# A change to a kernel

A Trainium2 kernel in raw Bass. Each change is traced through the code before it is run; then its result is given, and at the end why.

## The inputs

From the reference program:

~~~python
D_MODEL = 1024
BATCH = 1
SEQ = 1024
DEPTH = 1
N_MEM = 256
EPS = 1e-6
POOL_WINDOWS = (2, 4, 8, 16)
N_POOL_GROUPS = len(POOL_WINDOWS)
POOL_WIDTH = D_MODEL // 2
POOL_GC = POOL_WIDTH // N_POOL_GROUPS
FOX_HEADS = 8
FOX_DH = 64
FOX_WIDTH = FOX_HEADS * FOX_DH
Q_BLOCK = 128
GATE_WIDTH = 2 * D_MODEL
IN_SPLITS = (POOL_WIDTH, POOL_WIDTH + FOX_WIDTH, POOL_WIDTH + 2 * FOX_WIDTH,
             POOL_WIDTH + 3 * FOX_WIDTH, POOL_WIDTH + 3 * FOX_WIDTH + FOX_HEADS)
IN_COLS = POOL_WIDTH + 3 * FOX_WIDTH + FOX_HEADS + GATE_WIDTH
X_HEADS = 4
X_DH = 128
X_WIDTH = X_HEADS * X_DH
D_FF = ((8 * D_MODEL // 3 + 255) // 256) * 256
kernel_name = "hybrid_pool_fox_gated_block"
_drawn_inputs = setup_inputs
def setup_inputs(seed: int = 0) -> dict:
    key = jax.random.key(seed)
    ks = jax.random.split(key, 24)
    f32 = jnp.float32
    def nrm(k, shape, fan_in):
        return jax.random.normal(k, shape, f32) * (fan_in ** -0.5)
    def gain(k, shape):
        return 1.0 + 0.05 * jax.random.normal(k, shape, f32)
    L = DEPTH
    return {
        "x": jax.random.normal(ks[0], (BATCH, SEQ, D_MODEL), f32),
        "mem": jax.random.normal(ks[1], (BATCH, N_MEM, D_MODEL), f32),
        "norm_mix_g": gain(ks[2], (L, D_MODEL)),
        "w_in": nrm(ks[3], (L, D_MODEL, IN_COLS), D_MODEL),
        "b_forget": 3.0 + 0.5 * jax.random.normal(ks[4], (L, FOX_HEADS), f32),
        "b_gate": 0.02 * jax.random.normal(ks[5], (L, GATE_WIDTH), f32),
        "pool_w": nrm(ks[6], (L, N_POOL_GROUPS, POOL_GC, POOL_GC), POOL_GC),
        "pool_scale": gain(ks[7], (L, POOL_WIDTH)),
        "w_pool_out": nrm(ks[8], (L, POOL_WIDTH, D_MODEL), POOL_WIDTH),
        "w_fox_out": nrm(ks[9], (L, FOX_WIDTH, D_MODEL), FOX_WIDTH),
        "w_out": nrm(ks[10], (L, D_MODEL, D_MODEL), D_MODEL),
        "norm_x_g": gain(ks[11], (L, D_MODEL)),
        "norm_mem_g": gain(ks[12], (L, D_MODEL)),
        "w_xq": nrm(ks[13], (L, D_MODEL, X_WIDTH), D_MODEL),
        "w_xkv": nrm(ks[14], (L, D_MODEL, 2 * X_WIDTH), D_MODEL),
        "w_xo": nrm(ks[15], (L, X_WIDTH, D_MODEL), X_WIDTH),
        "norm_ffn_g": gain(ks[16], (L, D_MODEL)),
        "w_ffn_in": nrm(ks[17], (L, D_MODEL, 2 * D_FF), D_MODEL),
        "w_ffn_out": nrm(ks[18], (L, D_FF, D_MODEL), D_FF),
        "norm_final_g": gain(ks[19], (D_MODEL,)),
    }
def setup_inputs(seed=0):
    import zlib
    import numpy as np
    out = dict(_drawn_inputs(seed))
    spreads = {}
    factors = {'b_gate': 8.0, 'norm_x_g': 8.0, 'norm_mem_g': 7.502, 'norm_ffn_g': 8.0}
    for name, (base, spread) in spreads.items():
        noise = np.random.default_rng([zlib.crc32(name.encode()), seed]).standard_normal(out[name].shape)
        drawn = base * np.exp(spread * noise) if base else spread * noise
        out[name] = __import__('jax').numpy.asarray(drawn.astype(out[name].dtype))
    for name, factor in factors.items():
        out[name] = (out[name] * factor).astype(out[name].dtype)
    return out
~~~

## The kernel

This version passes the check below. Parts that the changes do not touch are left out, as marked.

~~~python
from contextlib import ExitStack
import concourse.bass as bass
from concourse import mybir
FP32 = mybir.dt.float32
F32R = mybir.dt.float32r
BF16 = mybir.dt.bfloat16
ALU = mybir.AluOpType
ACT = mybir.ActivationFunctionType
AX = mybir.AxisListType.X
P = 128
S = 1024
D = 1024
T = S // P
# ... lines 14 to 20 left out
HEADS, DH = 8, 64
PAIRS = HEADS // 2
FOX_W = HEADS * DH
# ... lines 24 to 32 left out
L_COLS = HEADS * S // P
# ... lines 34 to 37 left out
COL_F = COL_V + FOX_W
COL_G = COL_F + HEADS
C_PO = 0
C_FO = C_PO + 4
C_WO = C_FO + 4
C_XK = C_WO + 8
C_XV = C_XK + 4
C_XQ = C_XV + 4
C_XO = C_XQ + 4
C_FF = C_XO + 4
N_CHUNKS = C_FF
XT_MEM, XT_CROSS = 0, 2
XO_ORDER = [(t, n) for half in range(2) for n in range(2) for t in range(4 * half, 4 * half + 4)]
XO_ADDED = {tn: 2 * T + i + 1 for i, tn in enumerate(XO_ORDER)}
XO_OUT = {tn: 2 * (T - 1) + i + 1 for i, tn in enumerate(XO_ORDER)}
N_X, N_MEM, N_CROSS, N_FFN, N_OUT = 0, T, T + 2, 2 * T + 2, 3 * T + 2
OPS = ("B11", "B21", "B22", "T3", "T1", "T2", "T4")
P1, P2, P3, P7, P5, P6, P4 = range(7)
PAIRS_F = 2 * NJ
ORDER = ([(0, P1), (0, P2), (1, P1), (1, P2)] + [(0, q) for q in range(2, 7)] + [(1, q) for q in range(2, 7)]
         + [(g, q) for g in range(2, PAIRS_F) for q in range(7)])
NTH = {gq: n for n, gq in enumerate(ORDER)}
N_PROD = len(ORDER)
RING = 10
# ... lines 62 to 67 stand in the diff
SLOTS2 = 4
BANKS2 = ((2, 3, 4, 6), (0, 1, 5, 7))
T_AT = ("B11", "B22", "B12", "B12", "B11", "B12", "B21")
def evictions():
    at, n = {}, 0
    for g, q in ORDER:
        for what in {P2: ("C11",), P6: ("U2", "U3", "U4", "C22", "C12"), P4: ("C21",)}.get(q, ()):
            n += 1
            at[what, g] = n
    return at
EV = evictions()
EV2_OPS = (4, 4, 4, 20, 4, 8, 4)
EV2 = [sum(EV2_OPS[:i + 1]) for i in range(PROD2)]
EV2_TOKEN = [EV2[4] + 2 * (i + 1) for i in range(4)] + [EV2[5] + i + 1 for i in range(4)]
FREED = {P2: "C11", P3: "C12", P7: "U3", P5: "C22", P6: "U2", P4: "C21"}
NF = 16
PAIR_COL = ([COL_G + 2 * P * i for i in range(4)] + [COL_G + D, 0, 2 * P, COL_G + D + 2 * P, COL_G + D + 4 * P]
            + [COL_V, COL_V + 2 * P, COL_Q, COL_K, COL_Q + 2 * P, COL_K + 2 * P, COL_G + D + 6 * P])
GATE_OF = {0: 0, 1: 2, 2: 4, 3: 6, 4: 8, 7: 10, 8: 12, 15: 14}
U_PAIRS, V_PAIRS, QK0, QK_REST = (5, 6), (9, 10), (11, 12), (13, 14)
LAST_PAIR = NF - 1
STEADY = (P1, P2, P3, P6, P5, P7, P4)
EARLY = 4
STAGE = ([(g, q) for g in range(EARLY) for q in (P1, P2)]
         + [(0, P3), (0, P5), (0, P6), (0, P7), (1, P3), (1, P5), (1, P6), (0, P4), (1, P7), (1, P4)]
         + [(g, q) for g in (2, 3) for q in (P3, P6, P5, P7, P4)]
         + [(g, q) for g in range(EARLY, LAST_PAIR) for q in STEADY] + [(LAST_PAIR, q) for q in (P1, P2, P6)])
DEFER = (P7, P4, P5, P3)
ORDER1 = STAGE + [(LAST_PAIR, q) for q in DEFER]
# ... lines 97 to 100 left out
QUADS = ("C11", "C12", "C21", "C22")
# ... lines 102 to 124 left out
def front_counts():
    copied, summed, stored, signed = {}, {}, {}, {}
    nc_, ns_, ng_ = 0, 0, 0
    for n, (g, q) in enumerate(STAGE):
        for what in {P1: ("p1",), P6: ("u2",), P7: ("u3",)}.get(q, ()):
            nc_ += 1
            copied[what, g] = nc_
        for what in summed_at(g, q):
            ns_ += 1
            summed[what, g] = ns_
            if g in GATE_OF and g != LAST_PAIR and what in QUADS:
                ng_ += 1
                signed[what, g] = ng_
    for i in range(4):
        n = 0
        for g in range(NF):
            if g in GATE_OF or g in QK_REST or (g in QK0 and i >= 2):
                n += 1
                stored[i, g] = n
    return copied, summed, stored, signed
FX, FEV, FST, FSIG = front_counts()
def front_bank(g, q):
    if g < EARLY:
        return {P2: 4 + g % 2, P3: 4 + 2 * (g % 2), P5: 5 + 2 * (g % 2), P4: 4 + 2 * (g % 2)}.get(q, g)
    x, y, z, w = front_banks(g)
    return {P1: x, P6: x, P7: x, P2: y, P4: y, P3: z, P5: w}[q]
def front_banks(g):
    return (2, 3, 6, 7) if g % 2 else (0, 1, 4, 5)
# ... lines 153 to 158 stand in the diff
          w_fox_out, w_out, norm_x_g, norm_mem_g, w_xq, w_xkv, w_xo, norm_ffn_g, w_ffn_in,
          w_ffn_out, norm_final_g, out):
    x2, mem2, out2 = x[0], mem[0], out[0]
    w_in, w_out, w_xq, w_xkv, w_xo = w_in[0], w_out[0], w_xq[0], w_xkv[0], w_xo[0]
    w_pool_out, w_fox_out, pool_w = w_pool_out[0], w_fox_out[0], pool_w[0]
    w_ffn_in, w_ffn_out = w_ffn_in[0], w_ffn_out[0]
    gate_dram = nc.dram_tensor("gate_dram", [2 * KD, P, S], FP32).ap()
    qk_dram = nc.dram_tensor("qk_dram", [6, P, S], FP32).ap()
    d_dram = nc.dram_tensor("d_dram", [NG, P, S], FP32).ap()
    f_dram = nc.dram_tensor("f_dram", [2, HEADS, S], FP32).ap()
    negc_dram = nc.dram_tensor("negc_dram", [HEADS, S], FP32).ap()
    xr_dram = nc.dram_tensor("xr_dram", [T, P, D], FP32).ap()
    hs_dram = nc.dram_tensor("hs_dram", [NJ, P, 7, HALF], FP32).ap()
    ctx = ExitStack()
    with ctx:
        def keep(name, shape, dt=FP32):
            return ctx.enter_context(nc.sbuf_tensor(name, shape, dt))
        def place(name, kb, shape, dt=FP32):
            with ExitStack() as st:
                if kb:
                    st.enter_context(nc.sbuf_tensor(f"under_{name}", [P, int(kb * 256)], FP32))
                return st.enter_context(nc.sbuf_tensor(name, shape, dt))
        n_tiles = N_OUT + T
# ... lines 182 to 206 left out
        x_t = [place(f"x_t{i}", kb, [P, D]) for i, kb in enumerate((64, 68, 72, 76, 80, 84, 172, 156))]
# ... lines 208 to 210 left out
        h_hi = {q: place(f"h_hi_{q}", kb, [P, 4, HALF], F32R) for q, kb in front_kb.items()}
        h_lo = {q: place(f"h_lo_{q}", kb + 8, [P, 4, HALF], F32R) for q, kb in front_kb.items()}
# ... lines 213 to 218 left out
        p1_t, u2_t, u3_t = (place(f"{name}_t", kb, [P, HALF]) for name, kb in (("p1", 176), ("u2", 178), ("u3", 180)))
        f_raw = place("f_raw", 182, [P, 2 * KD, HEADS])
        f_w = place("f_w", 168, [P, 2 * KD, F_ROWS + HEADS], F32R)
        f_a, f_b, f_c, f_d, f_e = (place(f"f_{name}", 64 + 4 * i, [HEADS, S]) for i, name in enumerate("abcde"))
        l_a, l_b, l_c, l_d, l_e = (place(f"l_{name}", 84 + i / 4, [P, L_COLS]) for i, name in enumerate("abcde"))
        ones_row = place("ones_row", 136, [1, P])
        gain_row = place("gain_row", 144, [1, D])
        small_rows = place("small_rows", 138, [2 * KD + NG, P])
        u_sb = place("u_sb", 64, [P, NG, PAD + S])
        win = [place(f"win{i}", kb, [P, PAD + S]) for i, kb in enumerate((80.25, 160))]
        pooled = [place(f"pooled{i}", 164.25 + 4 * i, [P, S]) for i in range(2)]
        v_sb = place("v_sb", 64, [P, T, FOX_W])
        d_hi = place("d_hi", 0, [P, NG, S], F32R)
        d_lo = place("d_lo", 16, [P, NG, S], F32R)
        d_in_sb = place("d_in_sb", 16, [P, NG, S])
        pw_sb = place("pw_sb", 14, [P, NG, P])
        qk_first = place("qk_first", 148, [P, 2, HALF])
        qk_st = place("qk_st", 32, [P, 2, HALF])
        g_st = place("g_st", 36, [P, 2, HALF])
        za = [place(f"za{m}", kb, [P, S]) for m, kb in enumerate((40, 44, 48, 52, 56, 60, 32, 180))]
        q1 = [[place(f"q1_{i}{a}", (160, 88)[i] + 4 * a, [P, S], F32R) for a in range(2)] for i in range(2)]
        q2 = [[place(f"q2_{i}{a}", ((168, 172), (96, 176))[i][a], [P, S], F32R) for a in range(2)] for i in range(2)]
        k1 = [[place(f"k1_{i}{a}", (80, 100)[i] + 4 * a, [P, S], F32R) for a in range(2)] for i in range(2)]
# ... lines 242 to 247 stand in the diff
        o_hi = [place(f"o_hi{p}", kb, [P, S], F32R) for p, kb in enumerate(o_kb)]
        o_lo = [place(f"o_lo{p}", kb + 4, [P, S], F32R) for p, kb in enumerate(o_kb)]
        z_hi = place("z_hi", 96, [P, KD, S], F32R)
        z_lo = place("z_lo", 128, [P, KD, S], F32R)
        xr = place("xr", 64, [P, T, D])
        gain = place("gain", 168, [P, D])
        mem_in = place("mem_in", 24, [P, 2, D])
        xn_m = place("xn_m", 160, [P, 2, D])
        mt_hi = place("mt_hi", 32, [P, KD, MEM], F32R)
        mt_lo = place("mt_lo", 40, [P, KD, MEM], F32R)
        xk_hi = place("xk_hi", 0, [P, XH, MEM], F32R)
        xk_lo = place("xk_lo", 4, [P, XH, MEM], F32R)
        xv_hi = place("xv_hi", 8, [P, 2, XW], F32R)
        xv_lo = place("xv_lo", 12, [P, 2, XW], F32R)
        hx_hi = place("hx_hi", 96, [P, KD, S], F32R)
        hx_lo = place("hx_lo", 128, [P, KD, S], F32R)
        xn_x = [place(f"xn_x{i}", 160 + 4 * i, [P, D]) for i in range(2)]
        xq_hi = place("xq_hi", 16, [P, S], F32R)
        xq_lo = place("xq_lo", 20, [P, S], F32R)
        xp = place("xp", 24, [P, T, MEM])
        xo_hi = place("xo_hi", 32, [P, XH, S], F32R)
        xo_lo = place("xo_lo", 48, [P, XH, S], F32R)
        xpt_hi = place("xpt_hi", 160, [P, 2, HALF], F32R)
# ... lines 271 to 279 left out
        hf_hi = {q: place(f"hf_hi_{q}", kb, [P, 4, HALF], F32R) for q, kb in op_kb.items()}
        hf_lo = {q: place(f"hf_lo_{q}", kb + 8, [P, 4, HALF], F32R) for q, kb in op_kb.items()}
        raw_p = [place(f"raw_p{i}", 168 + 4 * i, [P, 4, 2 * P]) for i in range(2)]
        w_sum = place("w_sum", 24, [P, 4, HALF])
        late_hi = [place(f"late_hi{i}", kb, [P, HALF], F32R) for i, kb in enumerate((16, 20, 160, 164))]
        late_lo = [place(f"late_lo{i}", kb + 2, [P, HALF], F32R) for i, kb in enumerate((16, 20, 160, 164))]
# ... lines 286 to 292 left out
        wq = {q: place(f"wq_{q}", kb, [P, NJ, HALF]) for q, kb in quad_kb.items()}
# ... lines 294 to 303 left out
        ps = ctx.enter_context(nc.psum_tensor("ps", [P, 8, HALF], FP32))
# ... lines 305 to 315 left out
        f_copied, f_ev, f_signed, def_ev = sem("f_copied"), sem("f_ev"), sem("f_signed"), sem("def_ev")
        c_stored = [sem(f"c_stored_{q}") for q in QUADS]
# ... lines 318 to 329 left out
        sc_done, sc_biased, exp_ready, inv_ready, prob_ready = (
            sem("sc_done"), sem("sc_biased"), sem("exp_ready"), sem("inv_ready"), sem("prob_ready"))
        pt_done, pt_copied, pv_done, pv_copied, o_hi_ready, o_lo_ready = (
            sem("pt_done"), sem("pt_copied"), sem("pv_done"), sem("pv_copied"), sem("o_hi_ready"),
            sem("o_lo_ready"))
# ... lines 335 to 359 left out
        def cols(w, c0, n=P):
            return w[:, c0:c0 + n].rearrange("(k p) n -> p k n", p=P)
        def rows(w, k0, c0, n=HALF):
            return w[k0 * P:(k0 + 2) * P, c0:c0 + n].rearrange("(k p) n -> p k n", p=P)
        def chunk_view(k):
            if k < C_FO:
                return cols(w_pool_out, 2 * (k - C_PO) * P, 2 * P)
            if k < C_WO:
                return cols(w_fox_out, 2 * (k - C_FO) * P, 2 * P)
            if k < C_XK:
                n, r = divmod(k - C_WO, 4)
                return rows(w_out, 2 * r, n * HALF)
            if k < C_XV:
                return cols(w_xkv, (k - C_XK) * P)
            if k < C_XQ:
                return rows(w_xkv, 2 * (k - C_XV), XW)
            if k < C_XO:
                return cols(w_xq, (k - C_XQ) * P)
            if k < C_FF:
                n, r = divmod(k - C_XO, 2)
                return rows(w_xo, 2 * r, n * HALF)
            raise ValueError(k)
        block = ctx.enter_context(nc.Block())
        def half_of(h):
# ... lines 384 to 389 stand in the diff
        front_lo = [w_lo[i // 2][:, half_of(i % 2)] for i in range(RING1)]
        def front_raw(g, half):
            return raw_f[half] if g % 2 == 0 else w_raw[half][:, :].rearrange("p (k n) -> p k n", n=2 * P)
        def front_operand(g, q):
            if g in (2, 3) and q in (P1, P2):
                return e_raw[g - 2][0 if q == P1 else 1][:, :, :]
            if q in (P1, P2, P4):
                return front_raw(g, 0 if q == P1 else 1)[:, :, P:] if q == P4 else front_raw(g, 0 if q == P1 else 1)[:, :, 0:P]
            return by_k(s_sum1[:, {P7: 0, P6: 1, P3: 2, P5: 3}[q], :])
        def front_source(u):
            q, t, bank = front_unit(u)
            if u < 8:
                return x_t[t][:, half_of(u // 4)]
            if q == "B22":
                return x_t[4 + t][:, HALF:]
            return x_t[4 + t][:, 0:HALF] if q == "T3" else tok_f[:, t, :]
        def quadrant(g, i):
            r, h = divmod(i, 2)
            if g in U_PAIRS:
                return u_sb[:, 2 * (g - U_PAIRS[0]) + r, PAD + h * HALF:PAD + (h + 1) * HALF]
            return c_first[:, g, :] if g < EARLY and i == 0 else c_st[:, i, :]
        def stored_row(g, i):
            r, h = divmod(i, 2)
            if g in GATE_OF:
# ... lines 414 to 438 left out
        def _(sp):
# ... lines 440 to 462 left out
            def store_c(g, what):
                i = QUADS.index(what)
                if (i, g) not in FST:
                    return
                if g == LAST_PAIR and what != "C11":
                    sp.wait_ge(def_ev, {"C21": 2, "C22": 3, "C12": 4}[what])
                elif g in GATE_OF and g != LAST_PAIR:
# ... lines 470 to 472 left out
                sp.dma_start(stored_row(g, i), c_first[:, g, :] if g < EARLY and i == 0 else c_st[:, i, :]).then_inc(c_stored[i], 16)
# ... lines 474 to 476 left out
            for t in range(4):
                sp.dma_start(x_t[t][:], x2[tile_of(t), :]).then_inc(x_loaded[t], 16)
# ... lines 479 to 484 left out
            for t in range(4, T):
                sp.dma_start(x_t[t][:], x2[tile_of(t), :]).then_inc(x_loaded[t], 16)
# ... lines 487 to 506 left out
            for g in range(EARLY, LAST_PAIR):
# ... lines 508 to 514 left out
            store_c(LAST_PAIR, "C11")
            def load_qk(p, r):
# ... lines 517 to 522 left out
                else:
                    for s in range(4):
                        sp.wait_ge(c_stored[s], 16 * FST[s, QK_REST[1]])
# ... lines 526 to 536 left out
            for u in range(PAIRS * T + 1):
                p, i = divmod(u, T)
                if u == 1:
                    store_c(LAST_PAIR, "C21")
# ... lines 541 to 547 left out
                if u == 4:
                    store_c(LAST_PAIR, "C22")
                if u == 7:
                    store_c(LAST_PAIR, "C12")
                    for v in range(2):
                        load_gate(v)
                if i in (3, 5) and p + 1 < PAIRS:
                    load_qk(p + 1, (i + 1) // 2)
                if i in (6, 7) and p + 2 < PAIRS:
# ... lines 557 to 560 left out
                if u == PAIRS * T:
                    sp.wait_ge(w_used, C_FO)
                    for i in range(4):
                        sp.wait_ge(c_stored[i], 16 * FST[i, LAST_PAIR])
# ... lines 565 to 568 left out
            for n in range(SPLIT_AT[PAIRS * T] + 3, C_FF):
# ... lines 570 to 617 left out
            for i in range(T - 2):
                sp.wait_ge(out_ready, i + 1)
                sp.dma_start(out2[tile_of(LAST[i]), :], y_out[i % 4][:]).then_inc(out_stored[i % 4], 16)
            sp.wait_ge(ss_ready, N_OUT + T + 4 + 1)
            sp.dma_start(out2[tile_of(LAST[T - 2]), :], y_last[0][:]).then_inc(out_stored[2], 16)
            for h in range(2):
                sp.wait_ge(out_ready, T - 1 + h)
                sp.dma_start(out2[tile_of(LAST[T - 1]), half_of(h)], y_last[1][:, half_of(h)]).then_inc(out_stored[3], 16)
# ... lines 626 to 628 left out
        def _(pool):
# ... lines 630 to 703 left out
            def load_negc(h):
                if h >= 3:
                    pool.wait_ge(sc_biased, 2 * (T * ((h - 3) // 2) + T - 1) + (h - 3) % 2 + 1)
                pool.dma_start(negc[h % 3][:], negc_dram[h:h + 1, :].broadcast_to([P, S])).then_inc(negc_loaded[h % 3], 16)
            pool.wait_ge(negc_stored, 16)
            pool.wait_ge(op_lo, NTH1[LAST_PAIR - 1, P4] + 1)
            load_negc(0)
            load_negc(1)
            pool.wait_ge(f_ev, FEV["C11", LAST_PAIR])
            pool.wait_ge(s_sum, 4 * NF)
            for a in range(2):
                other = slice((1 - a) * DH, (2 - a) * DH)
# ... lines 716 to 733 left out
            for t in range(T):
                pool.dma_start(xr[:, t, :], x2[tile_of(t), :]).then_inc(xr_loaded, 16)
            pool.wait_ge(z_lo_ready, KD)
            for t in range(2):
                pool.dma_start(mem_in[:, t, :], mem2[tile_of(t), :]).then_inc(mem_loaded, 16)
# ... lines 739 to 847 left out
        def _(act):
            def split_hi(n):
# ... lines 850 to 854 left out
                nc.scalar.activation(w_hi[n % SLOTS][:], w_raw[n % RAWS][:], ACT.Copy).then_inc(hi_ready, 1)
# ... lines 856 to 859 left out
            def xt_hi_of(n, bank, dst):
                act.wait_ge(xt_done, n + 1)
                nc.scalar.activation(dst, two(bank).rearrange("p (k n) -> p k n", n=P), ACT.Copy).then_inc(xt_hi, 1)
# ... lines 863 to 866 left out
            def front_unit_hi(u):
# ... lines 868 to 871 left out
                nc.scalar.activation(h_hi[q][:, :, tile_of(t)], by_k(ps[:, bank, :]), ACT.Copy).then_inc(unit_hi, 1)
            def front_hi_of(n):
# ... lines 874 to 884 left out
                nc.scalar.activation(by_k(front_hi[n % RING1]), front_operand(g, q), ACT.Copy).then_inc(op_hi, 1)
            def qk_hi_of(p, r, src, a0=0, a1=2):
                which, h = divmod(r, 2)
                for a in range(a0, a1):
                    own, other = slice(a * DH, (a + 1) * DH), slice((1 - a) * DH, (2 - a) * DH)
                    if which == 0:
                        nc.scalar.activation(q1[p % 2][a][other, half_of(h)], src[own, :], ACT.Copy,
                                             scale=DH ** -0.5).then_inc(qk_hi, 1)
                    nc.scalar.activation((k1 if which else q1)[p % 2][a][own, half_of(h)], src[own, :], ACT.Copy,
                                         scale=1.0 if which else DH ** -0.5).then_inc(qk_hi, 1)
            def quadrant_ready(g, q):
                if g == LAST_PAIR or not summed_at(g, q):
# ... lines 897 to 920 left out
            for n, (g, q) in enumerate(STAGE):
                if q == P1:
# ... lines 923 to 925 left out
                    nc.scalar.activation(p1_t[:], ps[:, front_bank(g, q), :], ACT.Copy).then_inc(f_copied, 1)
                if q == P6:
# ... lines 928 to 930 left out
                    nc.scalar.activation((u2_last if g == LAST_PAIR else u2_t)[:], ps[:, front_bank(g, q), :],
                                         ACT.Copy).then_inc(f_copied, 1)
                if q == P7:
# ... lines 934 to 936 left out
                    nc.scalar.activation(u3_t[:], ps[:, front_bank(g, q), :], ACT.Copy).then_inc(f_copied, 1)
                if q == P1 and g - 1 in V_PAIRS:
# ... lines 939 to 941 left out
                    for i in range(4):
# ... lines 943 to 945 left out
                        nc.scalar.activation(v_sb[:, 4 * h:4 * h + 4, c0:c0 + P], by_k(ps[:, front_banks(g - 1)[i], :]),
                                             ACT.Copy).then_inc(v_copied, 1)
                for u in UNITS_AFTER.get(n, ()):
                    front_unit_hi(u)
                if n == 8:
                    act.wait_ge(f_w_step, 2)
                    nc.scalar.activation(f_w[:, :, 0:HEADS], f_raw[:], ACT.Copy).then_inc(f_w_step, 1)
# ... lines 953 to 956 left out
                if (g, q) == (1, P7):
                    act.wait_ge(f_moved, 1)
                    act.wait_ge(unit_lo, 28)
                    for h in range(2):
                        nc.scalar.activation(f_b[:, half_of(h)], ps[F_ROWS:F_ROWS + HEADS, 5 * h, :], ACT.Copy).then_inc(f_moved, 1)
                if (g, q) == (2, P6):
                    act.wait_ge(f_step, 2)
                    act.dma_start(f_dram[0], f_a[:]).then_inc(f_w_in, 16)
                if (g, q) == (2, P7):
                    act.wait_ge(f_w_in, 32)
                    act.dma_start(l_a[:], f_dram[0].rearrange("h (c n) -> (h c) n", n=L_COLS)).then_inc(f_w_in, 16)
                if (g, q) == (3, P6):
                    act.wait_ge(f_step, 5)
                    nc.scalar.activation(l_c[:], l_b[:], ACT.Exp).then_inc(f_moved, 1)
                if (g, q) == (3, P7):
                    act.wait_ge(f_step, 6)
                    nc.scalar.activation(l_e[:], l_d[:], ACT.Ln).then_inc(f_moved, 1)
                if (g, q) == (4, P1):
                    act.wait_ge(f_step, 13)
                    act.dma_start(f_dram[1].rearrange("h (c n) -> (h c) n", n=L_COLS), l_d[:]).then_inc(f_w_in, 16)
                if (g, q) == (4, P3):
                    act.wait_ge(f_w_in, 64)
                    act.dma_start(f_d[:], f_dram[1]).then_inc(f_w_in, 16)
                for m in splits_in(n):
                    front_hi_of(m)
                if n == 40:
                    act.wait_ge(consts_set, 7)
                    nc.scalar.activation(ident_b[:, 0:P], ident[:], ACT.Copy).then_inc(consts_set, 1)
                    nc.scalar.activation(mask_b[:, 0:P], mask[:], ACT.Copy).then_inc(consts_set, 1)
# ... lines 986 to 996 stand in the diff
            for u in range(PAIRS * T + 1):
# ... lines 998 to 1010 stand in the diff
                    n = (i + 1) * P
                    for a in range(2):
                        act.wait_ge(sc_biased, 2 * u + a + 1)
                        nc.scalar.activation(prob[u % 2][:, a, 0:n], prob[u % 2][:, a, 0:n], ACT.Exp,
                                             bias=neg_max[:, u % 2, a:a + 1], scale=-1.0,
                                             accum_out=prob_sum[:, u % 2, a:a + 1]).then_inc(exp_ready, 1)
                copy_groups(groups[2:])
                for m in MIXED_IN.get(u, ()):
                    g, h = divmod(m, 2)
                    act.wait_ge(mix_done, m + 1)
                    nc.scalar.activation(d_hi[:, g, half_of(h)], ps[:, MIX_BANK[m % 3], :], ACT.Copy,
                                         scale=ps_scale[:, g:g + 1]).then_inc(mix_hi, 1)
                if u < 3 * T and i in SPLIT_HI:
                    e, a0, a1 = SPLIT_HI[i]
                    act.wait_ge(qk_in[e % 2], 16 * (2 * p + e // 2 + 1))
                    qk_hi_of(p + 1, e, (qk_st if p else qk_first)[:, e % 2, :], a0, a1)
                if u in SPLIT_AT and u < PAIRS * T:
                    split_hi(SPLIT_AT[u])
                if u in (27, 28, 29):
                    o_hi_of(u - 27)
            pv_copy(PAIRS * T - 1)
            o_hi_of(PAIRS - 1)
            for m in (6, 7):
                act.wait_ge(gf_in[1], 64)
                nc.scalar.activation(gf[m][:], gf[m][:], ACT.Sigmoid, bias=bg[:, KD + m:KD + m + 1]).then_inc(gate_ready, 1)
            for j in range(4):
                split_hi(C_FO + 3 + j)
                for m in (2 * j, 2 * j + 1):
                    act.wait_ge(z_sum, m + 1)
                    nc.scalar.activation(z_hi[:, m, :], gf[m][:], ACT.Copy).then_inc(z_hi_ready, 1)
            for k in range(C_WO + 1, C_XK):
# ... lines 1042 to 1047 left out
                if k == C_WO + 4:
                    for t in range(2):
                        xt_hi_of(XT_MEM + t, 2 * t, mt_hi[:, :, tile_of(t)])
# ... lines 1051 to 1053 left out
            for s in range(10):
                if s >= 2:
                    xt_hi_of(XT_CROSS + s - 2, cross_banks(s - 2), hx_hi[:, :, tile_of(s - 2)])
# ... lines 1057 to 1061 left out
                if s in (2, 4):
                    act.wait_ge(w_used, C_XK + s)
                    nc.scalar.activation(xk_hi[:, s - 2:s, :], ps[:, s // 2 - 1, :].rearrange("p (h m) -> p h m", m=MEM),
                                         ACT.Copy).then_inc(kv_hi, 1)
                if s == 8:
                    act.wait_ge(w_used, C_XQ)
                    for t in range(2):
                        nc.scalar.activation(xv_hi[:, t, :], ps[:, 4 + t, :], ACT.Copy).then_inc(kv_hi, 1)
            def xpt_hi_of(h, half):
                act.wait_ge(xpt_done, 2 * h + half + 1)
                nc.scalar.activation(xpt_hi[:], ps[:, 4:6, :], ACT.Copy).then_inc(xpt_hi_ready, 1)
            def xo_hi_of(h, half):
                act.wait_ge(xpv_done, 2 * h + half + 1)
                nc.scalar.activation(xo_hi[:, h, half_of(half)], ps[:, 6 + half, :], ACT.Copy).then_inc(xo_hi_ready, 1)
            def xq_hi_of(h, half):
# ... lines 1077 to 1080 left out
                nc.scalar.activation(xq_hi[:, half_of(half)], ps[:, half, :], ACT.Copy).then_inc(xq_hi_ready, 1)
# ... lines 1082 to 1109 left out
            def operand_hi(n):
# ... lines 1111 to 1124 left out
                nc.scalar.activation(by_k(slot_hi[n % RING]), operand(g, q), ACT.Copy).then_inc(op_hi, 1)
            def unit_hi_of(u):
                q, t, bank = unit_of(u)
                act.wait_ge(unit_done, 28 + u + 1)
                nc.scalar.activation(hf_hi[q][:, :, tile_of(t)], by_k(ps[:, bank, :]), ACT.Copy).then_inc(unit_hi, 1)
# ... lines 1130 to 1158 left out
            def split2_hi(n):
# ... lines 1160 to 1166 left out
                nc.scalar.activation(s2_hi[n % SLOTS2][:], s_raw(n % SLOTS2), ACT.Copy).then_inc(s_split_hi, 1)
# ... lines 1168 to 1173 left out
                nc.scalar.activation(t2_hi[n % SLOTS2][:], wq[T_AT[i]][:, k, :], ACT.Copy).then_inc(t_split_hi, 1)
            for n, (g, q) in enumerate(ORDER):
                if q == P1:
# ... lines 1177 to 1181 left out
                    nc.scalar.activation(p1_sb[g % 2][:], ps[:, n % 8, :], ACT.Copy).then_inc(p1_ready, 1)
# ... lines 1183 to 1193 left out
            for n in range(SLOTS2, STEPS):
                split2_hi(n)
                if NJ + 3 <= n < NJ + 7:
                    t = n - NJ - 3
                    act.wait_ge(step_done, NJ)
                    nc.scalar.activation(p1_f[:, t, :], ps[:, BANKS2[0][t], :], ACT.Copy).then_inc(p1f_ready, 1)
# ... lines 1200 to 1219 left out
            nc.scalar.activation(y_last[0][:], y_last[0][:], ACT.Copy, scale=rstd[:, N_OUT + T - 2:N_OUT + T - 1]).then_inc(ss_ready, 1)
        @block.vector
        def _(dve):
# ... lines 1223 to 1258 left out
            def front_unit_lo(u):
                q, t, bank = front_unit(u)
                dve.wait_ge(unit_hi, u + 1)
                if u == 24:
                    dve.wait_ge(c_stored[0], 16 * EARLY)
                minus_hi(h_lo[q][:, :, tile_of(t)], by_k(ps[:, bank, :]), h_hi[q][:, :, tile_of(t)], unit_lo)
# ... lines 1265 to 1267 left out
            def quadrant_free(g, i):
# ... lines 1269 to 1272 left out
                before = [e for e in range(EARLY if i == 0 else 0, g) if (i, e) in FST]
                if before:
                    dve.wait_ge(c_stored[i], 16 * FST[i, before[-1]])
# ... lines 1276 to 1339 left out
            def window(g, e):
# ... lines 1341 to 1343 left out
                step(nc.vector.tensor_tensor(win[e % 2][:, PAD:], src[:, PAD:], src[:, PAD - (1 << e):PAD + S - (1 << e)], ALU.add))
# ... lines 1345 to 1356 left out
            def qk_lo_of(p, r, src, a0=0, a1=2):
                which, h = divmod(r, 2)
                dve.wait_ge(qk_hi, 12 * p + (4, 8, 10, 12)[r] - (2 if a1 == 1 else 0))
                for a in range(a0, a1):
                    own, other = slice(a * DH, (a + 1) * DH), slice((1 - a) * DH, (2 - a) * DH)
                    if which:
                        minus_hi(k1[p % 2][a][other, half_of(h)], src[own, :], k1[p % 2][a][own, half_of(h)], qk_lo)
                    else:
                        nc.vector.scalar_tensor_tensor(out=q2[p % 2][a][own, half_of(h)], in0=src[own, :], scalar=DH ** -0.5,
                                                       in1=q1[p % 2][a][own, half_of(h)].bitcast(FP32),
                                                       op0=ALU.mult, op1=ALU.subtract).then_inc(qk_lo, 1)
            def zero_q2(i):
                for a in range(2):
                    other = slice((1 - a) * DH, (2 - a) * DH)
# ... lines 1371 to 1432 left out
            def last_pair(d):
                dve.wait_ge(prod_done, N_STAGE + d + 1)
                bank = ps[:, 7, :]
                if d == 0:
                    dve.wait_ge(f_copied, FX["u2", LAST_PAIR])
                    nc.vector.tensor_tensor(u3_t[:], bank, u2_last[:], ALU.add).then_inc(def_ev, 1)
                if d == 1:
                    dve.wait_ge(def_ev, 1)
                    quadrant_free(LAST_PAIR, 2)
                    nc.vector.tensor_tensor(c_st[:, 2, :], u3_t[:], bank, ALU.subtract).then_inc(def_ev, 1)
                if d == 2:
                    quadrant_free(LAST_PAIR, 3)
                    nc.vector.tensor_tensor(c_st[:, 3, :], bank, u3_t[:], ALU.add).then_inc(def_ev, 1)
                if d == 3:
                    quadrant_free(LAST_PAIR, 1)
                    nc.vector.tensor_tensor(c_st[:, 1, :], bank, u2_last[:], ALU.add).then_inc(def_ev, 1)
# ... lines 1449 to 1456 left out
            def o_lo_of(p):
                dve.wait_ge(o_hi_ready, p + 1)
                minus_hi(o_lo[p][:], o_sb[:, p, :], o_hi[p][:], o_lo_ready)
            for u in range(PAIRS * T + 1):
                p, i = divmod(u, T)
                b, n = u % 2, (i + 1) * P
                for a in range(2 if u < PAIRS * T else 0):
# ... lines 1464 to 1466 left out
                    if u >= 2:
                        dve.wait_ge(pt_done, groups_before(u - 1))
# ... lines 1469 to 1476 left out
                for a in range(2 if u < PAIRS * T else 0):
# ... lines 1478 to 1499 left out
            o_lo_of(PAIRS - 1)
# ... lines 1501 to 1527 left out
            for k in range(C_WO + 1, C_XK):
# ... lines 1529 to 1536 left out
                if k == C_WO + 4:
                    for t in range(2):
                        xt_lo_of(XT_MEM + t, 2 * t, mt_hi[:, :, tile_of(t)], mt_lo[:, :, tile_of(t)])
# ... lines 1540 to 1542 left out
            for s in range(10):
                if s >= 2:
                    xt_lo_of(XT_CROSS + s - 2, cross_banks(s - 2), hx_hi[:, :, tile_of(s - 2)], hx_lo[:, :, tile_of(s - 2)])
# ... lines 1546 to 1617 left out
            def unit_lo_of(u):
                q, t, bank = unit_of(u)
                dve.wait_ge(unit_hi, 28 + u + 1)
                minus_hi(hf_lo[q][:, :, tile_of(t)], by_k(ps[:, bank, :]), hf_hi[q][:, :, tile_of(t)], unit_lo)
# ... lines 1622 to 1814 left out
        def _(pe):
# ... lines 1816 to 1819 left out
            def transpose_tile(src, bank, done):
                for k in range(KD):
                    last = nc.tensor.transpose(two(bank)[:, tile_of(k)], src[:, tile_of(k)], ident[:])
                last.then_inc(done, 1)
            def tokens_by(n, k0, x_hi, x_lo, first, last_chunk, bank_free, turns=0, done=None, after=None,
# ... lines 1825 to 1827 left out
                for t in order:
                    if first:
                        bank_free(t)
                    for r in range(2):
                        last = mm3(ps[:, t, :], x_hi[:, k0 + r, tile_of(t)], x_lo[:, k0 + r, tile_of(t)],
# ... lines 1833 to 1839 left out
            def front_unit_of(u):
# ... lines 1841 to 1858 left out
                for k in range(4):
                    last = nc.tensor.transpose(ps[:, bank, tile_of(k)], src[:, tile_of(k)], ident[:])
                last.then_inc(unit_done, 1)
            def front_product(n, bank, k0, k1):
                g, q = ORDER1[n]
                op, first = OPS[q], q not in (P6, P7) and (g, q) != (LAST_PAIR, P3) or (g, q) == (LAST_PAIR, P7)
                hi, lo = front_hi[n % RING1], front_lo[n % RING1]
                for k in range(k0, k1):
                    last = mm3(ps[:, bank, :], hi[:, tile_of(k)], lo[:, tile_of(k)], h_hi[op][:, k, :], h_lo[op][:, k, :],
# ... lines 1868 to 1880 left out
            def v_transposes(g):
                pe.wait_ge(f_ev, FEV["C21", g])
                for i in range(4):
                    for t in range(4):
                        last = nc.tensor.transpose(ps[:, front_banks(g)[i], tile_of(t)], c_st[:, i, tile_of(t)], ident[:])
# ... lines 1886 to 1956 left out
            def fill(f):
                if f < 16:
                    d, k = divmod(f, 4)
                    if k == 0:
                        pe.wait_ge(op_lo, N_STAGE + d + 1)
                        if d:
                            pe.wait_ge(def_ev, d)
                    front_product(N_STAGE + d, 7, k, k + 1)
                elif f < 24:
# ... lines 1966 to 1969 left out
                    if m == 1:
                        pe.wait_ge(def_ev, 4)
                    elif m >= 3:
                        pe.wait_ge(mix_lo, m - 2)
                    nc.tensor.matmul(ps[:, MIX_BANK[m % 3], :], pw_sb[:, g, :], d_in_sb[:, g, half_of(h)],
                                     start=True, stop=True).then_inc(mix_done, 1)
                else:
                    v, k = divmod(f - 24, 4)
                    c, h = divmod(v, 2)
                    n = C_PO + c // 2
                    if k == 0:
                        pe.wait_ge(lo_ready, n + 1)
                        if v == 0:
                            pe.wait_ge(mix_lo, 2 * NG)
                        else:
                            pe.wait_ge(za_done, v)
                    w = slice(2 * P * k + (c % 2) * P, 2 * P * k + (c % 2 + 1) * P)
                    last = mm3(ps[:, 7, :], w_hi[n % SLOTS][:, w], w_lo[n % SLOTS][:, w],
                               d_hi[:, k, half_of(h)], d_lo[:, k, half_of(h)], k == 0, k == 3)
                    if k == 3:
                        last.then_inc(po_done if v % 4 < 3 else w_used, 1)
            def beside(u, part):
                for f in range(FILL[2 * u + part], FILL[2 * u + part + 1]):
                    fill(f)
# ... lines 1994 to 2005 stand in the diff
                    if g >= 2:
                        pe.wait_ge(pt_copied, groups_before(v) + g - 1)
                    for j in range(j0, j0 + n):
                        last = nc.tensor.transpose(ps[:, 4 + g % 2, tile_of(j - j0)], prob[v % 2][:, a, tile_of(j)], ident[:])
                    last.then_inc(pt_done, 1)
            beside(0, 0)
            pe.wait_ge(consts_set, 9)
            pe.wait_ge(q2_zeroed, 2)
            pe.wait_ge(f_ev, FEV["C11", LAST_PAIR])
            pe.wait_ge(f_copied, FX["u2", LAST_PAIR])
            pe.wait_ge(v_copied, 8)
            for u in range(PAIRS * T + 1):
                p, i = divmod(u, T)
                v = u - 1
                groups = list(enumerate(groups_of(v % T))) if u else []
                if u < PAIRS * T:
                    pe.wait_ge(qk_lo, 8 * p + 8)
                    if p == 1:
                        pe.wait_ge(q2_zeroed, 4)
                    for a in range(2):
                        if u == 12:
                            pe.wait_ge(mix_lo, 6 + a)
                        if u:
                            pe.wait_ge(sc_biased, 2 * (u - 1) + a + 1)
                        q1a, k1a, q2a = q1[p % 2][a], k1[p % 2][a], q2[p % 2][a]
                        for c in range(0, i + 1, 4):
                            n = min(4, i + 1 - c)
                            keys = slice(c * P, (c + n) * P)
                            dst = ps[:, 2 * a + c // 4, 0:n * P]
                            diagonal = c + n == i + 1
                            nc.tensor.matmul(dst, q1a[:, tile_of(i)], k1a[:, keys], start=True, stop=False)
                            last = nc.tensor.matmul(dst, q2a[:, tile_of(i)], k1a[:, keys], start=False, stop=not diagonal)
                            if diagonal:
                                last = nc.tensor.matmul(dst[:, (n - 1) * P:], ident_b[:, 0:P], mask_b[:, 0:P], start=False, stop=True)
                        last.then_inc(sc_done, 1)
# ... lines 2041 to 2048 stand in the diff
                    beside(u, 0)
                if u and i == 0 and u < PAIRS * T:
                    beside(u, 1)
                transposed(v, groups[2:])
                if (u == 0 or i) and u < PAIRS * T:
                    beside(u, 1)
            def fox_group(j, c, h, k0, k1):
                n = C_FO + j
                for k in range(k0, k1):
                    w = slice(2 * P * k + c * P, 2 * P * k + (c + 1) * P)
                    last = mm3(ps[:, y_bank(c, h, j), :], w_hi[n % SLOTS][:, w], w_lo[n % SLOTS][:, w],
                               o_hi[k][:, half_of(h)], o_lo[k][:, half_of(h)], k == 0, k == 3)
                if h and k1 == 4:
                    last.then_inc(y_done if c == 0 else w_used, 1)
            pe.wait_ge(sc_biased, 2 * PAIRS * T)
            pe.wait_ge(lo_ready, C_FO + 1)
            pe.wait_ge(o_lo_ready, PAIRS - 1)
            for c in range(2):
                for h in range(2):
                    fox_group(0, c, h, 0, 3)
                if c == 0:
                    values(PAIRS * T - 1)
            pe.wait_ge(o_lo_ready, PAIRS)
# ... lines 2072 to 2074 left out
            pe.wait_ge(pv_copied, PAIRS * T)
# ... lines 2076 to 2106 left out
            for s in range(8):
                n = C_XK + s
                pe.wait_ge(lo_ready, n + 1)
                if s < XH:
                    pe.wait_ge(xr_added, T + s // 2 + 1)
                    for k in range(KD):
                        last = mm3(ps[:, s // 2, (s % 2) * MEM:(s % 2 + 1) * MEM], w_hi[n % SLOTS][:, tile_of(k)], w_lo[n % SLOTS][:, tile_of(k)],
                                   mt_hi[:, k, :], mt_lo[:, k, :], k == 0, k == KD - 1)
                else:
                    if s == XH:
                        pe.wait_ge(xr_added, 2 * T)
                    for t in range(2):
                        for r in range(2):
                            k = 2 * (s - XH) + r
                            last = mm3(ps[:, 4 + t, :], mt_hi[:, k, tile_of(t)], mt_lo[:, k, tile_of(t)],
# ... lines 2122 to 2125 left out
            def xq_quarter(h, q):
# ... lines 2127 to 2132 left out
                for k in range(4 * (q % 2), 4 * (q % 2) + 4):
                    last = mm3(ps[:, half, :], w_hi[n % SLOTS][:, tile_of(k)], w_lo[n % SLOTS][:, tile_of(k)],
# ... lines 2135 to 2137 left out
            def scores(h, half):
# ... lines 2139 to 2141 left out
                for q in range(4):
                    t = 4 * half + q
                    last = mm3(ps[:, 2 + q // 2, (q % 2) * MEM:(q % 2 + 1) * MEM], xq_hi[:, tile_of(t)], xq_lo[:, tile_of(t)],
                               xk_hi[:, h, :], xk_lo[:, h, :], True, True)
                last.then_inc(xs_done, 1)
            def xpt(h, half):
# ... lines 2148 to 2150 left out
                for m in range(2):
                    for t in range(4):
                        last = nc.tensor.transpose(ps[:, 4 + m, tile_of(t)], xp[:, 4 * half + t, tile_of(m)], ident[:])
                last.then_inc(xpt_done, 1)
            def xpv(h, half):
# ... lines 2156 to 2158 left out
                for m in range(2):
                    last = mm3(ps[:, 6 + half, :], xv_hi[:, m, tile_of(h)], xv_lo[:, m, tile_of(h)],
                               xpt_hi[:, m, :], xpt_lo[:, m, :], m == 0, m == 1)
                last.then_inc(xpv_done, 1)
            def w_xo_tile(t, parts=(0, 1)):
                wh, wl = w_hi[C_XO % SLOTS], w_lo[C_XO % SLOTS]
                for r in parts:
                    last = mm3(ps[:, t, :], xo_hi[:, r, tile_of(t)], xo_lo[:, r, tile_of(t)],
# ... lines 2167 to 2169 left out
            def xo_tile(t, n):
                for c in (1,) if n == 0 else (2, 3):
# ... lines 2172 to 2176 left out
                    for r in range(2):
                        last = mm3(ps[:, t, :], xo_hi[:, k0 + r, tile_of(t)], xo_lo[:, k0 + r, tile_of(t)],
# ... lines 2179 to 2226 left out
            def unit(u):
# ... lines 2228 to 2246 left out
                for k in range(4):
                    last = nc.tensor.transpose(ps[:, bank, tile_of(k)], src[:, tile_of(k)], ident[:])
# ... lines 2249 to 2257 left out
            def product(n):
# ... lines 2259 to 2271 left out
                for k in range(4):
                    last = mm3(ps[:, n % 8, :], hi[:, tile_of(k)], lo[:, tile_of(k)], h_hi_q[:, k, :], h_lo_q[:, k, :],
# ... lines 2274 to 2281 left out
            for n in range(STEPS):
# ... lines 2283 to 2293 left out
                if n < STEPS - SLOTS2:
# ... lines 2295 to 2297 left out
                    for t in range(4):
                        last = mm3(ps[:, BANKS2[i % 2][t], :], s2_hi[b][:, tile_of(t)], s2_lo[b][:, tile_of(t)],
                                   t2_hi[b][:], t2_lo[b][:], k == 0, False if i == PROD2 - 1 else k == NJ - 1)
                    last.then_inc(step_done, 1)
            for t in range(4):
                for n in range(STEPS - SLOTS2, STEPS):
# ... lines 2304 to 2307 left out
                    last = mm3(ps[:, BANKS2[(PROD2 - 1) % 2][t], :], s2_hi[b][:, tile_of(t)], s2_lo[b][:, tile_of(t)],
# ... lines 2309 to 2312 left out
def groups_of(i):
    return [(a, j0, min(4, i + 1 - j0)) for a in range(2) for j0 in range(0, i + 1, 4)]
def groups_before(u):
    return sum(len(groups_of(v % T)) for v in range(u))
_INS = ["x", "mem", "norm_mix_g", "w_in", "b_forget", "b_gate", "pool_w", "pool_scale", "w_pool_out", "w_fox_out",
        "w_out", "norm_x_g", "norm_mem_g", "w_xq", "w_xkv", "w_xo", "norm_ffn_g", "w_ffn_in", "w_ffn_out", "norm_final_g"]
def kernel(**inputs):
# ... lines 2320 to 2328 left out
    args.append(nc.dram_tensor("out_x", (1, S, D), FP32, kind="ExternalOutput").ap())
    build(nc, *args)
    return run_bass_kernel_spmd(nc, [arrays], core_ids=[0]).results[0]["out_x"]
~~~

## The check

Each version is built for the chip and then run in the instruction-level simulator with its race detector on. The run must end, and the outputs must be finite and agree with the reference within bounds. A version can fail by a data race, a semaphore race, a deadlock, NaN or inf, wrong values, a read of memory that it has not written, or a refusal by the build. The simulator fills memory that was never written with NaN and refuses most reads of bytes that still belong to an earlier tile.

## Change 1, to the kernel above

~~~diff
--- before.py
+++ after.py
@@ -62,6 +62,7 @@
 LEAD = 7
 S_AT = (0, 5, 3, 4, 1, 6, 2)
 LAST = (4, 5, 6, 7, 0, 1, 2, 3)
+PAIRED = 9
 PROD2 = 7
 STEPS = PROD2 * NJ
 GROUPS = ((0, 4), (4, 8), (8, 11))
@@ -153,6 +154,10 @@
 def front_unit(u):
     q, t = UNIT_SEQ[u]
     return q, t, u if u < 8 else 6 + u % 2 if u < 24 else (0, 5)[u % 2]
+def values_in(u):
+    if u < PAIRED + 2:
+        return (u - 2,) if u >= 2 else ()
+    return (u - 3, u - 2) if u % 2 == 0 and u > PAIRED + 2 else ()
 def unit_count(u):
     return FIRST_UNITS.index(u) + 1 if u < 8 else u + 1
 def build(nc, x, mem, norm_mix_g, w_in, b_forget, b_gate, pool_w, pool_scale, w_pool_out,
@@ -242,6 +247,7 @@
         negc = [place(f"negc{i}", kb, [P, S]) for i, kb in enumerate((112, 116, 108))]
         prob = [place(f"prob{i}", 120 + 8 * i, [P, 2, S]) for i in range(2)]
         prob_t = place("prob_t", 136, [P, 2, S])
+        odd_t = {kb: place(f"odd_t{kb}", kb, [P, S]) for kb in (156, 180, 108, 144)}
         o_sb = place("o_sb", 144, [P, PAIRS, S])
         gf = [place(f"gf{m}", 4 * m, [P, S]) for m in range(KD)]
         o_kb = (160, 168, 80, 64)
@@ -384,6 +390,10 @@
             return slice(h * HALF, (h + 1) * HALF)
         def tile_of(t):
             return slice(t * P, (t + 1) * P)
+        def turned(v, a):
+            if v % 2 == 0 or v < PAIRED:
+                return prob_t[:, a, :]
+            return odd_t[((156, 180), (108, 180), (108, 144))[(v >= 3 * T) + (v >= 29)][a]]
         slot_hi = [w_hi[(C_XO + 1 + i // 2) % SLOTS][:, half_of(i % 2)] for i in range(6)] + [t[:, :] for t in late_hi]
         slot_lo = [w_lo[(C_XO + 1 + i // 2) % SLOTS][:, half_of(i % 2)] for i in range(6)] + [t[:, :] for t in late_lo]
         front_hi = [w_hi[i // 2][:, half_of(i % 2)] for i in range(RING1)]
@@ -986,11 +996,8 @@
                 if n == 0:
                     front_square(7)
             def pv_copy(v):
-                act.wait_ge(pv_done, v + 1)
-                if v == 2 * T:
-                    for s in range(4):
-                        act.wait_ge(c_stored[s], 16 * FST[s, LAST_PAIR])
-                nc.scalar.activation(o_sb[:, v // T, tile_of(v % T)], ps[:, 6, 0:P], ACT.Copy).then_inc(pv_copied, 1)
+                act.wait_ge(pv_done, v + 1 + (v % 2 if PAIRED <= v < PAIRS * T - 2 else 0))
+                nc.scalar.activation(o_sb[:, v // T, tile_of(v % T)], ps[:, 6, tile_of(v % 2)], ACT.Copy).then_inc(pv_copied, 1)
             def o_hi_of(p):
                 act.wait_ge(pv_copied, T * (p + 1))
                 nc.scalar.activation(o_hi[p][:], o_sb[:, p, :], ACT.Copy).then_inc(o_hi_ready, 1)
@@ -998,13 +1005,19 @@
                 p, i = divmod(u, T)
                 if u == PAIRS * T:
                     split_hi(SPLIT_AT[u])
-                if u >= 2:
-                    pv_copy(u - 2)
+                for v in values_in(u):
+                    pv_copy(v)
+                if u == PAIRED + 1:
+                    act.wait_ge(def_ev, 4)
+                    for s in range(4):
+                        act.wait_ge(c_stored[s], 16 * FST[s, LAST_PAIR])
+                if u == 30:
+                    act.wait_ge(o_lo_ready, 1)
                 groups = list(enumerate(groups_of((u - 1) % T))) if u else []
                 def copy_groups(part):
                     for g, (a, j0, n) in part:
                         act.wait_ge(pt_done, groups_before(u - 1) + g + 1)
-                        nc.scalar.activation(prob_t[:, a, j0 * P:(j0 + n) * P], ps[:, 4 + g % 2, 0:n * P],
+                        nc.scalar.activation(turned(u - 1, a)[:, j0 * P:(j0 + n) * P], ps[:, 4 + g % 2, 0:n * P],
                                              ACT.Copy).then_inc(pt_copied, 1)
                 copy_groups(groups[:2])
                 if u < PAIRS * T:
@@ -1994,12 +2007,12 @@
             def values(v):
                 pe.wait_ge(pt_copied, groups_before(v + 1))
                 if v:
-                    pe.wait_ge(pv_copied, v)
+                    pe.wait_ge(pv_copied, v - (PAIRED < v and v % 2 == 0))
                 for j in range(v % T + 1):
                     for a in range(2):
                         hc = (2 * (v // T) + a) * DH
-                        last = nc.tensor.matmul(ps[a * DH:(a + 1) * DH, 6, 0:P], v_sb[:, j, hc:hc + DH],
-                                                prob_t[:, a, tile_of(j)], start=j == 0, stop=j == v % T)
+                        last = nc.tensor.matmul(ps[a * DH:(a + 1) * DH, 6, tile_of(v % 2)], v_sb[:, j, hc:hc + DH],
+                                                turned(v, a)[:, tile_of(j)], start=j == 0, stop=j == v % T)
                 last.then_inc(pv_done, 1)
             def transposed(v, groups):
                 for g, (a, j0, n) in groups:
@@ -2041,8 +2054,8 @@
                 if u and i == 0 and u < PAIRS * T:
                     beside(u, 0)
                 if u:
-                    if u >= 2:
-                        values(u - 2)
+                    for e in values_in(u):
+                        values(e)
                     pe.wait_ge(prob_ready, 2 * u)
                     transposed(v, groups[:2])
                 if i and u < PAIRS * T:
~~~

### Trace

1. The diff, hunk by hunk.
- `PAIRED = 9` and `values_in(u)` decide which units' value products run at trip u.
- `odd_t` adds [P, S] FP32 views (4 KiB each) at KiB 156, 180, 108 and 144. They are aliases, so no footprint grows.
- `turned(v, a)` picks `prob_t`, or `odd_t` for odd v from 9.
- ACT `pv_copy` changes its `pv_done` threshold and reads column block `v % 2` of PSUM bank 6. The `c_stored` waits move to u = 10, with a `def_ev` wait added, and an `o_lo_ready` wait appears at u = 30. The copies out of banks 4 and 5 go to `turned`.
- PE `values` changes its `pv_copied` threshold, its bank 6 columns and its moving operand.
- In the PE loop, `values(u - 2)` becomes a loop over `values_in(u)`.

2. Trips of `values_in`: u = 2 gives (0,), u = 10 gives (8,), u = 11 gives (), u = 12 gives (9, 10), u = 13 gives (), u = 14 gives (11, 12), and u = 32 gives (29, 30). `values(31)` and `pv_copy(31)` remain after or beside the loop. Every unit occurs once, in ascending order, on both ACT and PE, so `pv_done` and `pv_copied` still count units.

3. Bank 6 with two column blocks: does the second group's `start` destroy the first? `values(9)` writes columns 128:256 and `values(10)` writes 0:128, in that order. The Trainium skill's PSUM page says a starting matmul clears written bits over the bank and its quadrants but keeps the data. Group 9 is complete before group 10 starts, so nothing accumulates into 9 afterwards. Heads a = 0 and a = 1 occupy different quadrants, as before. The data survives.

4. Bank 6, PE against ACT. `pv_copy(9)` waits `pv_done` ≥ 9+1+1 = 11, which is after `values(10)`; `pv_copy(10)` waits 11. `values(10)` needs `pv_copied` ≥ 9 and `values(11)` needs 11, so both reads precede the next write. At the end, `pv_copy(29)` waits 31, `values(31)` waits 31 copied, and `pv_copy(31)` waits 32 because 31 is not below 30. No overlap and no circular wait here.

5. Reuse of `prob_t` and `odd_t`. At u = 11 ACT writes unit 10 to `prob_t`; its earlier `pv_copy(8)` waited for `values(8)`. At u = 12 it writes unit 11 to `odd_t` after `pv_copy(9)`, so `values(9)` has finished. At u = 13 it writes unit 12 to `prob_t` after `pv_copy(10)`. Each new write follows its last reader.

6. Aliases. Does `odd_t` at 156 overlay `o_sb` (144 to 160)? It covers the p = 3 slice, first written by `pv_copy(24)` at u = 26, after `values(23)`, the last user of 156. At 108 lies `negc[2]`; its last head is 5, in p = 2, whose biasing ended before exp(23) on ACT, and unit 25 is written at u = 26. At 144 lies the p = 0 slice of `o_sb`; `act.wait_ge(o_lo_ready, 1)` at u = 30 comes before unit 29 is copied there, and `o_lo_of(0)` is its last reader. At 180 lie `u3_t` and `za[7]`: the `def_ev` 4 wait closes the first, and the lines that write `za[7]` are left out.

7. Does `act.wait_ge(def_ev, 4)` at u = 10 stall? The PE's waits at u = 10 on `pt_copied` and `prob_ready` are met by ACT trips up to 9, so it reaches `beside(10, 0)` on its own. The full `FILL` table is not printed, but mixing needs `def_ev` 4 from m = 1, and u = 12 demands `mix_lo` 6. The deferred products are therefore early; no cycle is visible.

8. The removed `values(u - 2)` call carried `pe.wait_ge(pt_copied, groups_before(v + 1))`, that is `groups_before(u - 1)`: every ACT copy of the previous unit. It stood just before `transposed(v, groups[:2])`. In `transposed`, only `if g >= 2: pe.wait_ge(pt_copied, groups_before(v) + g - 1)` guards the banks; g = 0 and g = 1 have no wait of their own. On odd u from 11 there is now no `values` call. What orders the g = 0 write of bank 4 and g = 1 write of bank 5 after ACT's reads of the preceding unit?

9. Trip u = 11: the preceding unit is 9, i = 1, with two groups. ACT copies them at its trip 10 through `copy_groups(groups[:2])`, before exp(10). The PE waits `prob_ready` ≥ 22, which stems from exp(10) by way of the DVE. That orders the copies. Trip u = 13: unit 11 has i = 3, again two groups, again ordered.

10. Trip u = 15: the PE transposes unit 14 and the preceding unit is 13, i = 5. `groups_of(5)` gives (0,0,4), (0,4,2), (1,0,4), (1,4,2): groups 2 and 3 occupy banks 4 and 5. ACT trip 14 runs `copy_groups(groups[:2])`, then exp(14) with `exp_ready`, and only afterwards `copy_groups(groups[2:])`. The PE at u = 15 waits `sc_biased` ≥ 30 at most, `qk_lo` ≥ 16, `q2_zeroed` ≥ 4, and `prob_ready` ≥ 30. The printed producer side of these, the biasing and exp of unit 14, precedes ACT's copies of groups 2 and 3 or is independent of them. The last `pt_copied` wait by the PE was for group 3 of unit 13: `groups_before(13) + 2`, which covers only groups 0 and 1.

11. Could another path close it? DVE's `pt_done` wait concerns PE transposes, not ACT copies. `beside(14, 1)` may wait on `lo_ready` or `mix_lo`, but those name weight splits and mixes; no printed line ties them to these copies. Even trips are safe, since `values_in(u)` ends with u - 2 and its wait is whole. The same gap recurs at u = 17, 23, 25 and 31, where units 15, 15+6, 23 and 29 have four groups, so an incidental wait at one trip would have to recur at all five. The body of DVE's normalisation is left out.

12. Consequence: PE transposes may write bank 4 or 5 over all quadrants while ACT still reads group 2 or 3. The PSUM page says two engines on one bank and quadrant are not arbitrated and collide. Even where timing would usually finish the copies first, no semaphore orders the accesses.

13. Weighing. Bank 6, the probability buffers and the aliases are ordered. The lost `pt_copied` wait on odd trips is a missing order on the printed code whatever the timing, met first at u = 15. Wrong values would be a later consequence. The forecast is a data race in PSUM banks 4 and 5.

Verdict before the run: it fails with a data race (chance of passing: 10 in 100).

### Result

The version failed with a data race.

~~~text
PsumBankConflict: PSUM bank conflict (core 0): PE WRITE(ps) and the earlier Activation READ(ps) both use PSUM bank 4, partitions 0-31, and nothing orders them: the earlier instruction is Activation instruction #370 and engine PE is only synchronized with Activation instructions through #369.
Prior Instruction I-2567 : ACT Activation wait:S[pt_done]>=39 out=[dt.float32@odd_t180_set:[[1024, 128], [1, 512]]] in=[dt.float32@ps_set+2048:[[4096, 128], [1, 512]], 0, 1, 0] func=ActivationFunctionType.Copy  update:S[pt_copied]++1
Current Instruction I-9625 :  PE Matmult wait:S[prob_ready]>=30 out=[dt.float32@ps_set+2048:[[4096, 128], [1, 128]]] in=[dt.float32@ident_set:[[128, 128], [1, 128]], dt.float32@prob0_set:[[2048, 128], [1, 128]]] start_tensor_calc=True stop_tensor_calc=True is_transpose=True tile_size=(128, 128) tile_position=(0, 0) 
~~~

## Trying a fix

Step 10 found this. Activation's `pt_done` ≥ 39 copy is group 2 of unit 13 (36 + 2 + 1), bank 4 into `odd_t180`; PE's transpose at `prob_ready` ≥ 30 is u = 15, synchronized only through #369. An unconditional `pt_copied` wait before `transposed(v, groups[:2])` restores the order at every odd trip.

~~~diff
--- before.py
+++ after.py
@@ -2057,4 +2057,6 @@
                     for e in values_in(u):
                         values(e)
+                    if v:
+                        pe.wait_ge(pt_copied, groups_before(v))
                     pe.wait_ge(prob_ready, 2 * u)
                     transposed(v, groups[:2])
~~~

`groups_before(v)` counts every copy through unit v - 1, so both first transposes follow all reads of banks 4 and 5. Activation makes those copies in trip u - 1 from transposes the PE has already issued, the same order the old `values(u - 2)` wait imposed, so no deadlock should arise. The remaining risk is an alias at 180, 108 or 144 whose other users stand in left-out lines, likely the writes of `za[7]`. That risk is modest. Chance of passing: 85 in 100.

The patched version passed the check.

The run confirms that the wait removes the reported conflict and that the checker finds no other fault; the patched version was not run on a chip. It cures the race, with more order than needed: group 0 also waits for the bank 5 copy, as it did before the change, and on trips that call `values` just before, that call already waited. The "unconditional" wait stands under `if v:`, so u = 1 has none and needs none. The `za[7]` risk guessed at left-out lines.

## Why change 1 failed

The deciding rule, from the Trainium skill's PSUM page, is that accesses by two engines to one bank and quadrant must be ordered. The hardware does not arbitrate: an overlap raises an error, and a colliding reader mostly gets wrong data. A run on the chip could thus end in that error or with wrong data; none was made. Before the change, `values(u - 2)` protected groups 0 and 1 by its `pt_copied` wait.

The trace in hindsight. The forecast was right. Steps 8 to 10 decided it: the lost wait, then u = 15. Step 11's list of odd trips recounts correctly (preceding units 15, 21, 23 and 29), though the run shows only u = 15. Step 6's `za[7]`, step 7's `FILL` table and step 11's DVE body rested on left-out lines. Step 13 called the aliases ordered, which is more than step 6 had shown for `za[7]`. The message confirms that no DVE path closed the gap at u = 15; the patched version shows no checker fault from the aliases or the `def_ev` wait, which settles nothing about the chip.

To carry over. When calls are batched so that some loop trips skip them, list the waits inside the skipped call and check whether later code on that engine used them, here for reuse of PSUM banks by the first groups of the next unit.
